# A change to a kernel

A Trainium2 kernel in Tile. Each change is traced through the code before it is run; then its result is given, and at the end why.

## The inputs

From the reference program:

~~~python
D_MODEL = 1024
BATCH = 1
SEQ = 1024
DEPTH = 1
CHUNK = 64
D_MIX = D_MODEL
ATTN_HEADS = 8
ATTN_KV_HEADS = 2
HEAD_DIM = 64
ATTN_GROUP = ATTN_HEADS // ATTN_KV_HEADS
WINDOW = 128
WIN_CHUNKS = WINDOW // CHUNK
BAND = (WIN_CHUNKS + 1) * CHUNK
D_ATTN = ATTN_HEADS * HEAD_DIM
D_KV = ATTN_KV_HEADS * HEAD_DIM
POOL_WINDOWS = (2, 4, 8, 16)
POOL_GROUPS = len(POOL_WINDOWS)
D_POOL = D_MIX - D_ATTN
POOL_GROUP_DIM = D_POOL // POOL_GROUPS
D_IN = D_ATTN + 2 * D_KV + D_POOL
REL_BUCKETS = 32
REL_MAX_DIST = 128
PEER_KEYS = 128
PEER_EXPERTS = PEER_KEYS * PEER_KEYS
PEER_HEADS = 8
PEER_TOPK = 16
PEER_QDIM = 256
PEER_HALF = PEER_QDIM // 2
PEER_TOKEN_BLOCK = 128
EPS = 1e-6
NEG_INF = -1e30
kernel_name = "hybrid_swa_pool_peer_block"
_drawn_inputs = setup_inputs
def setup_inputs(seed: int = 0) -> dict:
    key = jax.random.key(seed)
    ks = jax.random.split(key, 15)
    n = jax.random.normal
    L = DEPTH
    return {
        "x": n(ks[0], (BATCH, SEQ, D_MODEL), jnp.float32),
        "norm1_g": 1.0 + 0.02 * n(ks[1], (L, D_MODEL), jnp.float32),
        "w_in": n(ks[2], (L, D_MODEL, D_IN), jnp.float32) * D_MODEL ** -0.5,
        "q_norm_g": 1.0 + 0.02 * n(ks[3], (L, HEAD_DIM), jnp.float32),
        "k_norm_g": 1.0 + 0.02 * n(ks[4], (L, HEAD_DIM), jnp.float32),
        "attn_sinks": 0.5 * n(ks[5], (L, ATTN_HEADS), jnp.float32),
        "rel_bias": 0.5 * n(ks[6], (REL_BUCKETS, ATTN_HEADS), jnp.float32),
        "pool_w": n(ks[7], (L, POOL_GROUPS, POOL_GROUP_DIM, POOL_GROUP_DIM), jnp.float32) * POOL_GROUP_DIM ** -0.5,
        "pool_scale": 1.0 + 0.02 * n(ks[8], (L, D_POOL), jnp.float32),
        "w_out": n(ks[9], (L, D_MIX, D_MODEL), jnp.float32) * D_MIX ** -0.5,
        "norm2_g": 1.0 + 0.02 * n(ks[10], (L, D_MODEL), jnp.float32),
        "peer_wq": n(ks[11], (L, D_MODEL, PEER_HEADS * PEER_QDIM), jnp.float32) * D_MODEL ** -0.5,
        "peer_subkeys": n(ks[12], (L, PEER_HEADS, 2, PEER_KEYS, PEER_HALF), jnp.float32) * PEER_HALF ** -0.5,
        "peer_u": n(ks[13], (L, PEER_EXPERTS, D_MODEL), jnp.float32) * D_MODEL ** -0.5,
        "peer_v": n(ks[14], (L, PEER_EXPERTS, D_MODEL), jnp.float32) * (PEER_HEADS * PEER_TOPK) ** -0.5,
    }
def setup_inputs(seed=0):
    import zlib
    import numpy as np
    out = dict(_drawn_inputs(seed))
    spreads = {}
    factors = {'norm1_g': 4.596,
     'q_norm_g': 8.0,
     'k_norm_g': 8.0,
     'attn_sinks': 8.0,
     'pool_scale': 15.73,
     'norm2_g': 64.0,
     'rel_bias': 4.738}
    for name, (base, spread) in spreads.items():
        noise = np.random.default_rng([zlib.crc32(name.encode()), seed]).standard_normal(out[name].shape)
        drawn = base * np.exp(spread * noise) if base else spread * noise
        out[name] = __import__('jax').numpy.asarray(drawn.astype(out[name].dtype))
    for name, factor in factors.items():
        out[name] = (out[name] * factor).astype(out[name].dtype)
    return out
~~~

## The kernel

This version passes the check below. Lines that stand in the diff are not repeated here, as marked.

~~~python
from contextlib import ExitStack
import numpy as np
import concourse.bass as bass
# ... lines 4 to 9 stand in the diff
AF = mybir.ActivationFunctionType
OP = mybir.AluOpType
AX = mybir.AxisListType
T, D, P = 1024, 1024, 128
NT = T // P
DC = D // P
HEADS, HD = 8, 64
WINDOWS = (2, 4, 8, 16)
KEYS, PH, TOPK = 128, 8, 16
NEXP = KEYS * KEYS
# ... lines 20 to 29 stand in the diff
    edges = np.array([8, 12, 16, 23, 32, 46, 64, 91])
    large = 7 + (n[:, None] >= edges[None, :]).sum(1)
    bucket = np.where(rel > 0, 16, 0) + np.where(n < 8, n, np.minimum(large, 15))
    hot = (np.arange(32)[:, None] == bucket[None, :]).astype(np.float32)
    t = np.arange(P)
    band = np.zeros((P, 3, 4, P), np.float32)
    for g, w in enumerate(WINDOWS):
        lag = t[None, :] - t[:, None]
        here = (lag >= 0) & (lag < w)
        band[:, 0, g] = here / np.float32(w)
        band[:, 1, g] = ((lag + P) < w) / np.float32(w)
        band[:, 2, g] = here / np.minimum(t + 1, w).astype(np.float32)[None, :]
        for b in (0, 2):
            band[:, b, g] -= np.eye(P, dtype=np.float32)
    iot = np.broadcast_to(np.arange(16, dtype=np.float32)[:, None], (16, 16)).reshape(1, 256)
    return {
        "hot": hot,
# ... lines 47 to 76 stand in the diff
    kg = const("kg", [P, HD], a["k_g"])
    late = {}
    def late_consts():
        late["band"] = const("band", [P, 3, 4, P], a["band"].rearrange("p (a g t) -> p a g t", a=3, g=4))
        late["poolw"] = const("poolw", [P, 4, P], a["pool_w"].rearrange("g c d -> c g d"))
# ... lines 82 to 108 stand in the diff
                                                     ap=[[RW, P], [1, 256]]))
# ... lines 110 to 132 stand in the diff
        V.tensor_tensor(qn.rearrange("p (h d) -> p h d", d=HD), yq.rearrange("p (h d) -> p h d", d=HD),
                        rq[:, 0:8, None].to_broadcast([P, 8, HD]), op=OP.mult)
        kn = W.tile([P, 128], F32, name="kn")
        k3 = kn.rearrange("p (h d) -> p h d", d=HD)
        V.tensor_tensor(k3, ykv[:, :128].rearrange("p (h d) -> p h d", d=HD),
                        rq[:, 8:10, None].to_broadcast([P, 2, HD]), op=OP.mult)
        V.tensor_tensor(k3, k3, gqk[:, None, :].to_broadcast([P, 2, HD]), op=OP.mult)
        yield
        p = ps()
        for g in range(4):
            E.transpose(p[:, g * P:(g + 1) * P], qn[:, g * P:(g + 1) * P], ident)
        qT = W.tile([P, 4, P], F32, name="w2", bufs=6)
        S.activation(qT.rearrange("p g t -> p (g t)"), p, AF.Copy)
        p = ps()
        E.transpose(p[:, :P], kn, ident)
# ... lines 148 to 154 stand in the diff
        kTs = (carry.get("kT"), kT)
        vs = (carry.get("ykv"), ykv)
        for gp in range(2):
            for j in range(2):
                p = ps().rearrange("p (g k) -> p g k", g=2)
                for g in range(2):
                    for b in blks:
                        E.matmul(p[:, g, b * P:(b + 1) * P], qT[j * 64:(j + 1) * 64, 2 * gp + g, :],
                                 kTs[b][j * 64:(j + 1) * 64, :], start=True, stop=True)
                V.scalar_tensor_tensor(prob[:, j, 2 * gp:2 * gp + 2, c0:], p[:, :, c0:], 0.125,
# ... lines 165 to 177 stand in the diff
            S.activation(pr[:, h, :], pr[:, h, :], AF.Exp, bias=neg[:, h:h + 1], accum_out=den[:, h:h + 1])
        yield
        yield
        V.tensor_tensor(den[:, :8], den[:, :8], den[:, 8:16], op=OP.add)
# ... lines 182 to 188 stand in the diff
                for g in range(4):
# ... lines 190 to 199 stand in the diff
        ypp = carry.get("yp")
        for g in range(4):
            E.matmul(pd[:, g * P:(g + 1) * P], yp[:, g * P:(g + 1) * P], band[:, 2 if i == 0 else 0, g, :],
                     start=True, stop=(i == 0))
            if i:
                E.matmul(pd[:, g * P:(g + 1) * P], ypp[96:128, g * P:(g + 1) * P], band[96:128, 1, g, :],
                         start=False, stop=True)
        dT = W.tile([P, 512], F32, name="w2", bufs=6)
        S.activation(dT, pd, AF.Copy)
        yield
        pg = ps()
        for g in range(4):
            E.matmul(pg[:, g * P:(g + 1) * P], poolw[:, g, :], dT[:, g * P:(g + 1) * P], start=True, stop=True)
        for g in range(4):
            S.activation(cT[:, 4 + g, :], pg[:, g * P:(g + 1) * P], AF.Copy, scale=pscale[:, g:g + 1])
# ... lines 215 to 220 stand in the diff
        V.tensor_tensor(cand[:, :, :64].rearrange("p h (a b) -> p h a b", a=4),
                        v4[:, :, 0, 0:4, None].to_broadcast([P, PH, 4, 16]),
                        v4[:, :, 1, None, :].to_broadcast([P, PH, 4, 16]), op=OP.add)
        V.tensor_tensor(cand[:, :, 64:].rearrange("p h (a b) -> p h a b", a=12),
                        v4[:, :, 0, 4:, None].to_broadcast([P, PH, 12, 4]),
                        v4[:, :, 1, None, 0:4].to_broadcast([P, PH, 12, 4]), op=OP.add)
        ixf = W.tile([P, PH, 2, 16], F16, name="ixf", bufs=1)
        V.tensor_copy(ixf.rearrange("p h s j -> p (h s j)"), ix.rearrange("p a j -> p (a j)"))
        yield
        best = W.tile([P, PH, 16], F32, name="best", bufs=1)
        pos = W.tile([P, PH, 16], U32, name="pos", bufs=1)
        for h in range(PH):
            top16(cand[:, h, :], best[:, h, :], pos[:, h, :], CW)
            if h % 2:
                yield
        flat = lambda t: t.rearrange("p h r -> p (h r)")
        sh = W.tile([P, 2, 128], U32, name="sh", bufs=1)
        V.tensor_scalar(sh[:, 0, :], flat(pos), 4, None, op0=OP.logical_shift_right)
# ... lines 239 to 256 stand in the diff
                V.tensor_tensor(hit[:, :, :n, :], hit[:, :, :n, :], hit[:, :, n:2 * n, :], op=OP.add)
# ... lines 258 to 431 stand in the diff
    g = {k: np.asarray(v) for k, v in inputs.items()}
    cc = np.ascontiguousarray
    x = g["x"][0]
    order = [h for q in range(4) for h in (q, q + 4)]
    w_in = g["w_in"][0]
    w_q = w_in[:, :512].reshape(D, HEADS, HD)[:, order].reshape(D, 512)
# ... lines 438 to 443 stand in the diff
        "g1": cc(g["norm1_g"][0].reshape(DC, P).T),
        "w_in": cc(np.concatenate([w_q, w_in[:, 512:]], axis=1)),
        "q_g": rep(g["q_norm_g"][0]),
        "k_g": rep(g["k_norm_g"][0]),
        "sinks": rep(g["attn_sinks"][0]),
        "rel_bias": cc(g["rel_bias"]),
        "pool_w": cc(g["pool_w"][0]),
        "pool_scale": cc(g["pool_scale"][0].reshape(4, P).T),
        "w_out": cc(np.concatenate([w_oa, w_out[512:]], axis=0)),
# ... lines 453 to 460 stand in the diff
    a = {k: nc.dram_tensor(k, v.shape, mybir.dt.from_np(v.dtype), kind="ExternalInput").ap()
         for k, v in arrays.items()}
    a["out"] = nc.dram_tensor("out", (T, D), F32, kind="ExternalOutput").ap()
    with tile.TileContext(nc) as tc, ExitStack() as ctx:
        body(tc, ctx, a)
    r = _run(nc, [arrays], core_ids=[0])
    return r.results[0]["out"].reshape(1, T, D)
~~~

## The check

Each version is built for the chip and then run in the instruction-level simulator with its race detector on. The run must end, and the outputs must be finite and agree with the reference within bounds. A version can fail by a data race, a semaphore race, a deadlock, NaN or inf, wrong values, a read of memory that it has not written, or a refusal by the build. The simulator fills memory that was never written with NaN and refuses most reads of bytes that still belong to an earlier tile. Tile gives a tile its slot at its first write; tiles of one tag take their slots in the order in which the code first writes them, while other ready work may be reordered; a deadlock over slots is found when the kernel is built.

## Change 1, to the kernel above

~~~diff
--- before.py
+++ after.py
@@ -4,6 +4,8 @@
 import concourse.tile as tile
 from concourse import mybir
 F32 = mybir.dt.float32
+F32R = mybir.dt.float32r
+BF16 = mybir.dt.bfloat16
 F16 = mybir.dt.float16
 I32 = mybir.dt.int32
 U32 = mybir.dt.uint32
@@ -20,10 +22,20 @@
 EPS = 1e-6
 NEG = -1e30
 LOW = -3.0e38
+COUNTS = (60, 110, 53)
+EARLY = 0.8
 RW = 384
 CW = 112
 GROUP = 2
+GATHERED = (0, 6, 7)
+DENSE = (1, 2, 3, 4, 5)
+ND = len(DENSE)
+DT = ND * P
+NH = DT // 2
 GBUFS = 5
+CHUNK = 4
+TCH = 32
+NTC = DT // TCH
 def shape_consts():
     rel = np.arange(RW) - 255
     n = np.abs(rel)
@@ -47,30 +59,100 @@
         "band": band.reshape(P, 3 * 4 * P),
         "ident": np.eye(P, dtype=np.float32),
         "iot": np.ascontiguousarray(np.broadcast_to(iot, (P, 256))),
+        "iote": np.ascontiguousarray(np.broadcast_to(
+            np.arange(P, dtype=np.float32)[None, :, None], (P, P, 8))).reshape(P, P * 8),
     }
 def body(tc, ctx, a):
     nc = tc.nc
     DR = ctx.enter_context(tc.tile_pool(name="dram", bufs=1, space=bass.MemoryType.DRAM))
     C = ctx.enter_context(tc.tile_pool(name="consts", bufs=1))
     G = ctx.enter_context(tc.tile_pool(name="gather", bufs=GBUFS))
+    PS = ctx.enter_context(tc.tile_pool(name="psum", bufs=1, space=bass.MemoryType.PSUM))
+    V, S, E, Q = nc.vector, nc.scalar, nc.tensor, nc.gpsimd
+    pools = {}
+    def ps():
+        return PS.tile([P, 512], F32, name="ps", bufs=6)
+    x1d = DR.tile([T, D], F32, name="x1d")
+    h2d = DR.tile([T, D], F32, name="h2d")
+    h2Td = DR.tile([ND, P, D], F32, name="h2Td")
+    gd = DR.tile([KEYS // CHUNK, P, NTC, CHUNK, TCH], F32, name="gd")
+    EX = {}
+    out = a["out"]
+    gathers = [(i, s, k) for i in GATHERED for s in range(2) for k in range(128)]
+    tabs = (a["u"], a["v"])
+    st = {"issued": 0, "done": 0, "credit": 0.0}
+    rows = {}
+    def issue(upto):
+        while st["issued"] < min(upto, len(gathers)):
+            i, s, k = gathers[st["issued"]]
+            if i not in EX:
+                return
+            r = G.tile([P, D], F32, name="row")
+            Q.indirect_dma_start(out=r, out_offset=None, in_=tabs[s],
+                                 in_offset=bass.IndirectOffsetOnAxis(ap=EX[i][0][:, k:k + 1], axis=0))
+            rows[st["issued"]] = r
+            st["issued"] += 1
+    def gather_step():
+        n = st["done"]
+        if n >= len(gathers) or gathers[n][0] not in EX:
+            return False
+        i, s, k = gathers[n]
+        if k == 0:
+            tmp = G.tile([P, D], F32, name="row")
+            nc.sync.dma_start(tmp, (x1d if s else h2d)[i * P:(i + 1) * P, :])
+            st["vec"] = PS.tile([P, D], F32, name="vec")
+            S.activation(st["vec"], tmp, AF.Copy)
+            if s == 0:
+                st["act"] = G.tile([P, P], F32, name="act", bufs=2)
+        issue(n + GBUFS - 1)
+        r = rows.pop(n)
+        vec = st["vec"]
+        if s == 0:
+            V.scalar_tensor_tensor(r, r, 1.0, vec, op0=OP.mult, op1=OP.mult, accum_out=st["act"][:, k:k + 1])
+            if k == P - 1:
+                gl = G.tile([P, P], F32, name="act", bufs=2)
+                S.activation(gl, st["act"], AF.Gelu)
+                V.tensor_tensor(gl, gl, EX[i][1], op=OP.mult)
+                st["gl"] = gl
+        else:
+            V.scalar_tensor_tensor(vec, r, st["gl"][:, k:k + 1], vec, op0=OP.mult, op1=OP.add)
+            if k == P - 1:
+                o = G.tile([P, D], F32, name="row")
+                S.activation(o, vec, AF.Copy)
+                nc.sync.dma_start(out[i * P:(i + 1) * P, :], o)
+        st["done"] += 1
+        return True
+    def flow(x):
+        st["credit"] += x
+        while st["credit"] >= 1:
+            st["credit"] -= 1
+            if not gather_step():
+                st["credit"] = 0.0
+    with ExitStack() as c1:
+        front(tc, c1, a, locals())
+    with ExitStack() as c2:
+        back(tc, c2, a, locals())
+    while gather_step():
+        pass
+def front(tc, ctx, a, env):
+    nc = tc.nc
+    C, PS, DR, EX, ps, flow = (env[k] for k in ("C", "PS", "DR", "EX", "ps", "flow"))
+    x1d, h2d, h2Td, gd = (env[k] for k in ("x1d", "h2d", "h2Td", "gd"))
+    V, S, E, Q = nc.vector, nc.scalar, nc.tensor, nc.gpsimd
     W = ctx.enter_context(tc.tile_pool(name="work", bufs=2))
-    PS = ctx.enter_context(tc.tile_pool(name="psum", bufs=8, space=bass.MemoryType.PSUM))
-    ctx.enter_context(tc.manual_schedule())
-    V, S, E, Q = nc.vector, nc.scalar, nc.tensor, nc.gpsimd
-    def ps():
-        return PS.tile([P, 512], F32, name="ps")
-    def const(name, shape, src, dt=F32, eng=None):
-        t = C.tile(shape, dt, name=name)
-        (eng or nc.sync).dma_start(t, src)
+    def const(name, shape, src, dt=F32):
+        t = W.tile(shape, dt, name=name, bufs=1)
+        nc.sync.dma_start(t, src)
         return t
-    def wload(src, name="w"):
-        t = W.tile([P, DC, 512], F32, name="w")
+    def wload(src, name):
         n = src.shape[1]
+        t = W.tile([P, DC, 256], F32, name=name, bufs=2)
         nc.sync.dma_start(t[:, :, :n], src.rearrange("(c p) n -> p c n", p=P))
         return t
+    def wchunks(src):
+        return [src[:, c:c + 256] for c in range(0, src.shape[1], 256)]
     ident = const("ident", [P, P], a["ident"])
     g1c = const("g1c", [P, DC], a["g1"])
-    hot = const("hot", [32, RW], a["hot"])
     relb = const("relb", [32, HEADS], a["rel_bias"])
     sinkb = const("sinkb", [P, HEADS], a["sinks"])
     qg = const("qg", [P, HD], a["q_g"])
@@ -82,27 +164,32 @@
         late["pscale"] = const("pscale", [P, 4], a["pool_scale"])
         late["g2b"] = const("g2b", [P, D], a["g2"])
         late["skT"] = const("skT", [P, 2 * PH, KEYS], a["skT"].rearrange("h d n -> d h n"))
-        late["iotf"] = const("iotf", [P, 256], a["iot"])
-        t = C.tile([P, 256], F16, name="iot")
-        V.tensor_copy(t, late["iotf"])
-        late["iot"] = t
-    half = C.tile([P, 16], F32, name="half")
+        f = W.tile([P, D], F32, name="h2", bufs=1)
+        nc.sync.dma_start(f[:, :256], a["iot"])
+        late["iot"] = W.tile([P, 256], F16, name="iot", bufs=1)
+        V.tensor_copy(late["iot"], f[:, :256])
+        f = W.tile([P, D], F32, name="h2", bufs=1)
+        nc.sync.dma_start(f, a["iote"])
+        late["iote"] = W.tile([P, P, 8], BF16, name="iote", bufs=1)
+        V.tensor_copy(late["iote"].rearrange("p e t -> p (e t)"), f)
+    half = W.tile([P, 16], F32, name="half", bufs=1)
     V.memset(half, -0.5)
-    gqk = C.tile([P, HD], F32, name="gqk")
+    gqk = W.tile([P, HD], F32, name="gqk", bufs=1)
     V.tensor_mul(gqk, qg, kg)
-    bias = C.tile([P, HEADS, 256], F32, name="bias")
+    bias = W.tile([P, HEADS, 256], F32, name="bias", bufs=1)
     def make_bias():
-        rep = W.tile([P, D], F32, name="junk", bufs=1)[0:32, :].rearrange("p (h n) -> p h n", h=HEADS)
+        rep = W.tile([P, 2048], F32, name="prob", bufs=1)[0:32, :D].rearrange("p (h n) -> p h n", h=HEADS)
         for h in range(HEADS):
             V.tensor_copy(rep[:, h, :], relb[:, h:h + 1].to_broadcast([32, P]))
+        hot = W.tile([P, 512], F32, name="w2", bufs=6)
+        nc.sync.dma_start(hot[0:32, :RW], a["hot"])
         skew = DR.tile([HEADS, P * (RW + 1)], F32, name="skew")
         for h in range(HEADS):
             p = ps()
-            E.matmul(p[:, :RW], rep[:, h, :], hot, start=True, stop=True)
+            E.matmul(p[:, :RW], rep[:, h, :], hot[0:32, :RW], start=True, stop=True)
             tr = W.tile([P, 512], F32, name="w2", bufs=6)
             S.activation(tr[:, :RW], p[:, :RW], AF.Copy)
-            nc.sync.dma_start(
-                skew[h].rearrange("(p c) -> p c", c=RW + 1)[:, :RW], tr[:, :RW])
+            nc.sync.dma_start(skew[h].rearrange("(p c) -> p c", c=RW + 1)[:, :RW], tr[:, :RW])
         for h in range(HEADS):
             src = skew[h]
             nc.sync.dma_start(bias[:, h, :], bass.AP(tensor=src.tensor, offset=src.offset + 127,
@@ -110,23 +197,19 @@
         V.memset(bias[0:64, :, 192:256], NEG)
         V.memset(bias[64:128, :, 0:64], NEG)
     def rpow(ss, n, scale):
-        r = W.tile([P, 16], F32, name="rs", bufs=8)
+        r = W.tile([P, 16], F32, name="rs", bufs=10)
         V.tensor_scalar(r[:, :n], ss, scale, EPS, op0=OP.mult, op1=OP.add)
-        r2 = W.tile([P, 16], F32, name="rs", bufs=8)
+        r2 = W.tile([P, 16], F32, name="rs", bufs=10)
         Q.tensor_tensor(r2[:, :n], r[:, :n], half[:, :n], op=OP.pow)
         return r2
-    x_nat = a["x"]
-    h2d = DR.tile([T, D], F32, name="h2d")
-    x1d = DR.tile([T, D], F32, name="x1d")
     carry = {}
-    EX = {}
-    def attn(i, rstd, yq, ykv, yp, xt):
-        sq = W.tile([P, D], F32, name="junk", bufs=1)[:, :640]
+    def attn(i, yq, ykv, yp):
+        sq = W.tile([P, 2048], F32, name="prob", bufs=1)
         S.activation(sq[:, :512], yq, AF.Square)
-        S.activation(sq[:, 512:], ykv[:, :128], AF.Square)
-        yield
-        ss = W.tile([P, 16], F32, name="rs", bufs=8)
-        V.tensor_reduce(ss[:, :10], sq.rearrange("p (h d) -> p h d", d=HD), AX.X, OP.add)
+        S.activation(sq[:, 512:640], ykv[:, :128], AF.Square)
+        yield
+        ss = W.tile([P, 16], F32, name="rs", bufs=10)
+        V.tensor_reduce(ss[:, :10], sq[:, :640].rearrange("p (h d) -> p h d", d=HD), AX.X, OP.add)
         rq = rpow(ss[:, :10], 10, 1.0 / HD)
         yield
         qn = W.tile([P, 512], F32, name="w2", bufs=6)
@@ -148,7 +231,7 @@
         kT = W.tile([P, P], F32, name="kT", bufs=3)
         S.activation(kT, p[:, :P], AF.Copy)
         yield
-        prob = W.tile([P, 2, 4, 256], F32, name="prob", bufs=1)
+        prob = W.tile([P, 2048], F32, name="prob", bufs=1).rearrange("p (j g k) -> p j g k", j=2, g=4)
         b4 = bias.rearrange("p (j g) k -> p j g k", j=2)
         c0 = 128 if i == 0 else 0
         blks = (1,) if i == 0 else (0, 1)
@@ -165,13 +248,13 @@
                                        b4[:, j, 2 * gp:2 * gp + 2, c0:], op0=OP.mult, op1=OP.add)
                 yield
         pr = prob.rearrange("p j g k -> p (j g) k")[:, :, c0:]
-        mx = W.tile([P, 16], F32, name="rs", bufs=8)
+        mx = W.tile([P, 16], F32, name="rs", bufs=10)
         V.tensor_reduce(mx[:, :8], pr, AX.X, OP.max)
         V.tensor_tensor(mx[:, :8], mx[:, :8], sinkb, op=OP.max)
-        neg = W.tile([P, 16], F32, name="rs", bufs=8)
+        neg = W.tile([P, 16], F32, name="rs", bufs=10)
         V.tensor_scalar(neg[:, :8], mx[:, :8], -1.0, None, op0=OP.mult)
         V.tensor_tensor(neg[:, 8:16], sinkb, mx[:, :8], op=OP.subtract)
-        den = W.tile([P, 16], F32, name="rs", bufs=8)
+        den = W.tile([P, 16], F32, name="rs", bufs=10)
         yield
         S.activation(den[:, 8:16], neg[:, 8:16], AF.Exp)
         for h in range(8):
@@ -182,7 +265,7 @@
         V.reciprocal(den[:, :8], den[:, :8])
         V.tensor_tensor(pr, pr, den[:, :8, None].to_broadcast([P, 8, 256 - c0]), op=OP.mult)
         yield
-        po = ps()
+        pTs = {}
         for j in range(2):
             for b in blks:
                 p = ps()
@@ -190,10 +273,14 @@
                     E.transpose(p[:, g * P:(g + 1) * P], prob[:, j, g, b * P:(b + 1) * P], ident)
                 pT = W.tile([P, 512], F32, name="w2", bufs=6)
                 S.activation(pT, p, AF.Copy)
-                E.matmul(po[j * 64:(j + 1) * 64, :], vs[b][:, 128 + j * 64:128 + (j + 1) * 64], pT,
+                pTs[j, b] = pT
+                yield
+        po = ps()
+        for j in range(2):
+            for b in blks:
+                E.matmul(po[j * 64:(j + 1) * 64, :], vs[b][:, 128 + j * 64:128 + (j + 1) * 64], pTs[j, b],
                          start=(b == blks[0]), stop=(b == 1))
-                yield
-        cT = W.tile([P, DC, P], F32, name="cT", bufs=GROUP)
+        cT = W.tile([P, DC, P], F32, name="T8", bufs=2)
         S.activation(cT[:, 0:4, :].rearrange("p g t -> p (g t)"), po, AF.Copy)
         band, poolw, pscale = late["band"], late["poolw"], late["pscale"]
         pd = ps()
@@ -215,6 +302,88 @@
         carry["kT"], carry["ykv"], carry["yp"] = kT, ykv, yp
         carry["cT", i] = cT
         yield
+    def stage1(tiles):
+        xs, xts, rs = {}, {}, {}
+        for i in tiles:
+            xs[i] = W.tile([P, D], F32, name="x", bufs=GROUP)
+            nc.sync.dma_start(xs[i], a["x"][i * P:(i + 1) * P, :])
+            xts[i] = W.tile([P, DC, P], F32, name="T8", bufs=2)
+            nc.sync.dma_start(xts[i], a["xT"].rearrange("(c p) t -> p c t", p=P)[:, :, i * P:(i + 1) * P])
+        wi = wchunks(a["w_in"])
+        wt = [wload(wi[0], "w1"), wload(wi[1], "w1")]
+        for i in tiles:
+            junk = W.tile([P, 2048], F32, name="prob", bufs=1)[:, :D]
+            ss = W.tile([P, 16], F32, name="rs", bufs=10)
+            S.activation(junk, xs[i], AF.Square, accum_out=ss[:, :1])
+            for d in range(DC):
+                S.activation(xts[i][:, d, :], xts[i][:, d, :], AF.Copy, scale=g1c[:, d:d + 1])
+            r = rpow(ss[:, :1], 1, 1.0 / D)
+            rs[i] = W.tile([P, 1], F32, name="rstd", bufs=2 * GROUP)
+            V.tensor_copy(rs[i], r[:, :1])
+            yield
+        if tiles[0] == 0:
+            make_bias()
+            late_consts()
+        Y = {i: (W.tile([P, 512], F32, name="yq", bufs=GROUP), W.tile([P, 256], F32, name="ykv", bufs=GROUP + 1),
+                 W.tile([P, 512], F32, name="yp", bufs=GROUP + 1)) for i in tiles}
+        where = ((0, 0), (0, 256), (1, 0), (2, 0), (2, 256))
+        for c in range(5):
+            w = wt.pop(0)
+            for i in tiles:
+                p = ps()
+                for d in range(DC):
+                    E.matmul(p[:, :256], xts[i][:, d, :], w[:, d, :], start=(d == 0), stop=(d == DC - 1))
+                b, o = where[c]
+                S.activation(Y[i][b][:, o:o + 256], p[:, :256], AF.Copy, scale=rs[i])
+                yield
+            if c + 2 < 5:
+                wt.append(wload(wi[c + 2], "w1"))
+        wo = wchunks(a["w_out"])
+        wt = [wload(wo[0], "w1"), wload(wo[1], "w1")]
+        for i in tiles:
+            yield from attn(i, *Y[i])
+        cTs = {i: carry.pop(("cT", i)) for i in tiles}
+        for c in range(4):
+            w = wt.pop(0)
+            for i in tiles:
+                p = ps()
+                for k in range(DC):
+                    E.matmul(p[:, :256], cTs[i][:, k, :], w[:, k, :], start=(k == 0), stop=(k == DC - 1))
+                yield
+                V.tensor_tensor(xs[i][:, c * 256:(c + 1) * 256], p[:, :256], xs[i][:, c * 256:(c + 1) * 256],
+                                op=OP.add)
+            if c + 2 < 4:
+                wt.append(wload(wo[c + 2], "w1"))
+        for m, i in enumerate(tiles):
+            nc.sync.dma_start(x1d[i * P:(i + 1) * P, :], xs[i])
+            junk = W.tile([P, 2048], F32, name="prob", bufs=1)[:, :D]
+            ss = W.tile([P, 16], F32, name="rs", bufs=10)
+            S.activation(junk, xs[i], AF.Square, accum_out=ss[:, :1])
+            yield
+            r = rpow(ss[:, :1], 1, 1.0 / D)
+            yield
+            h2 = W.tile([P, D], F32, name="h2", bufs=1)
+            V.scalar_tensor_tensor(h2, xs[i], r[:, 0:1], late["g2b"], op0=OP.mult, op1=OP.mult)
+            if i in GATHERED:
+                nc.sync.dma_start(h2d[i * P:(i + 1) * P, :], h2)
+            yield
+            h2T = W.tile([P, DC, P], F32, name="h2T", bufs=2)
+            for hf in range(2):
+                p = ps()
+                for d in range(4):
+                    E.transpose(p[:, d * P:(d + 1) * P], h2[:, (hf * 4 + d) * P:(hf * 4 + d + 1) * P], ident)
+                S.activation(h2T[:, hf * 4:hf * 4 + 4, :], p.rearrange("p (d t) -> p d t", d=4), AF.Copy)
+            if i in DENSE:
+                nc.sync.dma_start(h2Td[DENSE.index(i)], h2T.rearrange("p c t -> p (c t)"))
+            carry["h2T", i] = h2T
+            yield
+    def top16(src, val, ind, n):
+        V.max(val[:, 0:8], src)
+        V.max_index(ind[:, 0:8], val[:, 0:8], src)
+        rest = W.tile([P, 128], F32, name="rest", bufs=2)
+        V.match_replace(rest[:, :n], val[:, 0:8], src, LOW)
+        V.max(val[:, 8:16], rest[:, :n])
+        V.max_index(ind[:, 8:16], val[:, 8:16], rest[:, :n])
     def topk(i, vv, ix):
         v4 = vv.rearrange("p (h s) j -> p h s j", s=2)
         cand = W.tile([P, PH, CW], F32, name="cand", bufs=1)
@@ -239,18 +408,17 @@
         V.tensor_scalar(sh[:, 1, :], flat(pos), 2, None, op0=OP.logical_shift_right)
         ij = W.tile([P, 2, 128], F16, name="ij", bufs=1)
         V.scalar_tensor_tensor(ij[:, 0, :], sh[:, 1, :], -12.0, sh[:, 0, :], op0=OP.add, op1=OP.max)
-        st = W.tile([P, 128], F32, name="st", bufs=1)
-        V.tensor_scalar(st, ij[:, 0, :], 4.0, 48.0, op0=OP.mult, op1=OP.add)
-        V.scalar_tensor_tensor(st, ij[:, 0, :], 16.0, st, op0=OP.mult, op1=OP.min)
-        V.tensor_tensor(ij[:, 1, :], flat(pos), st, op=OP.subtract)
-        yield
-        iot = late["iot"]
-        e12 = W.tile([P, 2, 128], F16, name="e12", bufs=1)
+        tm = W.tile([P, 128], F32, name="tm", bufs=1)
+        V.tensor_scalar(tm, ij[:, 0, :], 4.0, 48.0, op0=OP.mult, op1=OP.add)
+        V.scalar_tensor_tensor(tm, ij[:, 0, :], 16.0, tm, op0=OP.mult, op1=OP.min)
+        V.tensor_tensor(ij[:, 1, :], flat(pos), tm, op=OP.subtract)
+        yield
+        e12 = W.tile([P, 2, 128], F32, name="e12", bufs=1)
         for s in range(2):
             hit = W.tile([P, PH, 16, 16], F16, name="hit", bufs=1)
             sel = ij[:, s, :].rearrange("p (h r) -> p h r", h=PH)
             V.tensor_tensor(hit, sel[:, :, None, :].to_broadcast([P, PH, 16, 16]),
-                            iot.rearrange("p (i r) -> p i r", i=16)[:, None, :, :].to_broadcast([P, PH, 16, 16]),
+                            late["iot"].rearrange("p (i r) -> p i r", i=16)[:, None, :, :].to_broadcast([P, PH, 16, 16]),
                             op=OP.is_equal)
             V.tensor_tensor(hit, hit, ixf[:, :, s, :, None].to_broadcast([P, PH, 16, 16]), op=OP.mult)
             for n in (8, 4, 2):
@@ -258,174 +426,225 @@
             V.tensor_tensor(e12[:, s, :].rearrange("p (h r) -> p h r", h=PH), hit[:, :, 0, :], hit[:, :, 1, :],
                             op=OP.add)
             yield
-        idx = W.tile([P, 128], I32, name="idx", bufs=NT)
-        V.scalar_tensor_tensor(idx, e12[:, 0, :], float(KEYS), e12[:, 1, :], op0=OP.mult, op1=OP.add)
-        gate = W.tile([P, PH, 16], F32, name="gate", bufs=NT)
+        keep = i in GATHERED
+        gate = (C if keep else W).tile([P, PH, 16], F32, name=f"gate{i}" if keep else "gate", bufs=1)
         V.tensor_tensor(gate, best, best[:, :, 0:1].to_broadcast([P, PH, 16]), op=OP.subtract)
+        if keep:
+            idx = C.tile([P, 128], I32, name=f"idx{i}", bufs=1)
+            V.scalar_tensor_tensor(idx, e12[:, 1, :], float(KEYS), e12[:, 0, :], op0=OP.mult, op1=OP.add)
         yield
         S.activation(gate, gate, AF.Exp)
         yield
-        sm = W.tile([P, 16], F32, name="rs", bufs=8)
+        sm = W.tile([P, 16], F32, name="rs2", bufs=2)
         V.tensor_reduce(sm[:, :8], gate, AX.X, OP.add)
         V.reciprocal(sm[:, :8], sm[:, :8])
         V.tensor_tensor(gate, gate, sm[:, :8, None].to_broadcast([P, PH, 16]), op=OP.mult)
-        EX[i] = (idx, gate.rearrange("p h r -> p (h r)"))
-        yield
-    def top16(src, val, ind, n):
-        V.max(val[:, 0:8], src)
-        V.max_index(ind[:, 0:8], val[:, 0:8], src)
-        rest = W.tile([P, 128], F32, name="rest", bufs=2)
-        V.match_replace(rest[:, :n], val[:, 0:8], src, LOW)
-        V.max(val[:, 8:16], rest[:, :n])
-        V.max_index(ind[:, 8:16], val[:, 8:16], rest[:, :n])
-    def phase_a(tiles):
-        n = len(tiles)
-        xs, xts, rs = {}, {}, {}
-        for i in tiles:
-            xs[i] = W.tile([P, D], F32, name="x", bufs=GROUP)
-            nc.sync.dma_start(xs[i], x_nat[i * P:(i + 1) * P, :])
-            xts[i] = W.tile([P, DC, P], F32, name="xT", bufs=GROUP)
-            nc.sync.dma_start(xts[i], a["xT"].rearrange("(c p) t -> p c t", p=P)[:, :, i * P:(i + 1) * P])
-        wts = {}
-        wts[0] = wload(a["w_in"][:, 0:512])
-        for i in tiles:
-            junk = W.tile([P, D], F32, name="junk", bufs=1)
-            ss = W.tile([P, 16], F32, name="rs", bufs=8)
-            S.activation(junk, xs[i], AF.Square, accum_out=ss[:, :1])
-            r = rpow(ss[:, :1], 1, 1.0 / D)
-            rs[i] = W.tile([P, 1], F32, name="rstd", bufs=2 * GROUP)
-            V.tensor_copy(rs[i], r[:, :1])
-            yield
-        if tiles[0] == 0:
-            make_bias()
-            late_consts()
-        Y = {i: [None] * 3 for i in tiles}
-        names = ("yq", "ykv", "yp")
-        widths = (512, 256, 512)
-        starts = (0, 512, 768)
-        for c in range(3):
-            w = wts[c]
-            if c < 2:
-                wts[c + 1] = wload(a["w_in"][:, starts[c + 1]:starts[c + 1] + widths[c + 1]])
-            for d in range(DC):
-                V.tensor_scalar(w[:, d, :widths[c]], w[:, d, :widths[c]], g1c[:, d:d + 1], None, op0=OP.mult)
-                if d % 2:
-                    yield
-            for i in tiles:
-                p = ps()
-                for d in range(DC):
-                    E.matmul(p[:, :widths[c]], xts[i][:, d, :], w[:, d, :widths[c]], start=(d == 0), stop=(d == DC - 1))
-                y = W.tile([P, widths[c]], F32, name=names[c], bufs=GROUP + (c > 0))
-                S.activation(y, p[:, :widths[c]], AF.Copy, scale=rs[i])
-                Y[i][c] = y
-                yield
-        wo = [wload(a["w_out"][:, 0:512]), wload(a["w_out"][:, 512:])]
-        for i in tiles:
-            yield from attn(i, rs[i], *Y[i], xs[i])
-        for i in tiles:
-            cT = carry.pop(("cT", i))
-            for hf in range(2):
-                p = ps()
-                for k in range(DC):
-                    E.matmul(p, cT[:, k, :], wo[hf][:, k, :], start=(k == 0), stop=(k == DC - 1))
-                yield
-                V.tensor_tensor(xs[i][:, hf * 512:(hf + 1) * 512], p, xs[i][:, hf * 512:(hf + 1) * 512], op=OP.add)
-            nc.sync.dma_start(x1d[i * P:(i + 1) * P, :], xs[i])
-            yield
-        h2T = W.tile([P, DC, GROUP * P], F32, name="h2T", bufs=1)
-        wq = {0: wload(a["wq"][:, 0:512]), 1: wload(a["wq"][:, 512:1024])}
-        for m, i in enumerate(tiles):
-            junk = W.tile([P, D], F32, name="junk", bufs=1)
-            ss = W.tile([P, 16], F32, name="rs", bufs=8)
-            S.activation(junk, xs[i], AF.Square, accum_out=ss[:, :1])
-            yield
-            r = rpow(ss[:, :1], 1, 1.0 / D)
-            yield
-            h2 = W.tile([P, D], F32, name="h2", bufs=1)
-            V.scalar_tensor_tensor(h2, xs[i], r[:, 0:1], late["g2b"], op0=OP.mult, op1=OP.mult)
-            nc.sync.dma_start(h2d[i * P:(i + 1) * P, :], h2)
-            yield
-            for hf in range(2):
-                p = ps()
-                for d in range(4):
-                    E.transpose(p[:, d * P:(d + 1) * P], h2[:, (hf * 4 + d) * P:(hf * 4 + d + 1) * P], ident)
-                S.activation(h2T[:, hf * 4:hf * 4 + 4, m * P:(m + 1) * P], p.rearrange("p (d t) -> p d t", d=4), AF.Copy)
-            yield
+        if keep:
+            EX[i] = (idx, gate.rearrange("p h r -> p (h r)"))
+        else:
+            p = ps()
+            for s in range(2):
+                E.transpose(p[:, s * P:(s + 1) * P], e12[:, s, :], ident)
+            E.transpose(p[:, 2 * P:3 * P], gate.rearrange("p h r -> p (h r)"), ident)
+            ekT = W.tile([P, 2, P], BF16, name="ekT", bufs=3)
+            S.activation(ekT.rearrange("p s t -> p (s t)"), p[:, :2 * P], AF.Copy)
+            gT = W.tile([P, P], F32, name="gT", bufs=3)
+            S.activation(gT, p[:, 2 * P:3 * P], AF.Copy)
+            carry["G", i] = (ekT, gT)
+        yield
+    def stage2(tiles):
+        wqs = wchunks(a["wq"])
+        wt = [wload(wqs[0], "wb"), wload(wqs[1], "wb")]
         vv = {i: W.tile([P, 2 * PH, 16], F32, name="vv", bufs=GROUP) for i in tiles}
         ix = {i: W.tile([P, 2 * PH, 16], U32, name="ix", bufs=GROUP) for i in tiles}
-        for c in range(4):
-            qT = W.tile([P, 4, GROUP * P], F32, name="qT2", bufs=1)
-            w = wq[c]
-            for u in range(4):
-                p = ps()
-                for d in range(DC):
-                    E.matmul(p[:, :n * P], w[:, d, u * P:(u + 1) * P], h2T[:, d, :n * P],
-                             start=(d == 0), stop=(d == DC - 1))
-                S.activation(qT[:, u, :n * P], p[:, :n * P], AF.Copy)
-                yield
-            if c + 2 < 4:
-                wq[c + 2] = wload(a["wq"][:, (c + 2) * 512:(c + 3) * 512])
+        for c in range(8):
+            qT = W.tile([P, 2, GROUP, P], F32, name="s2", bufs=3)
+            w = wt.pop(0)
+            p = ps()
+            for u in range(2):
+                for m, i in enumerate(tiles):
+                    for d in range(DC):
+                        E.matmul(p[:, (u * 2 + m) * P:(u * 2 + m + 1) * P], w[:, d, u * P:(u + 1) * P],
+                                 carry["h2T", i][:, d, :], start=(d == 0), stop=(d == DC - 1))
+            S.activation(qT.rearrange("p u m t -> p (u m t)"), p, AF.Copy)
+            if c + 2 < 8:
+                wt.append(wload(wqs[c + 2], "wb"))
+            yield
+            p = ps()
             for m, i in enumerate(tiles):
-                p = ps()
-                for u in range(4):
-                    E.matmul(p[:, u * KEYS:(u + 1) * KEYS], qT[:, u, m * P:(m + 1) * P],
-                             late["skT"][:, c * 4 + u, :], start=True, stop=True)
-                sc = W.tile([P, 4, KEYS], F32, name="sc", bufs=2)
-                S.activation(sc.rearrange("p u n -> p (u n)"), p, AF.Copy)
-                yield
-                for u in range(4):
-                    top16(sc[:, u, :], vv[i][:, c * 4 + u, :], ix[i][:, c * 4 + u, :], KEYS)
+                for u in range(2):
+                    E.matmul(p[:, (m * 2 + u) * KEYS:(m * 2 + u + 1) * KEYS], qT[:, u, m, :],
+                             late["skT"][:, c * 2 + u, :], start=True, stop=True)
+            sc = W.tile([P, 512], F32, name="s2", bufs=3)
+            S.activation(sc, p, AF.Copy)
+            yield
+            for m, i in enumerate(tiles):
+                for u in range(2):
+                    top16(sc[:, (m * 2 + u) * KEYS:(m * 2 + u + 1) * KEYS], vv[i][:, c * 2 + u, :],
+                          ix[i][:, c * 2 + u, :], KEYS)
                     yield
         for i in tiles:
             yield from topk(i, vv[i], ix[i])
-    out = a["out"]
-    gathers = [(i, s, k) for i in range(NT) for s in range(2) for k in range(128)]
-    rows = {}
-    state = {"n": 0}
-    tabs = (a["u"], a["v"])
-    def issue(upto):
-        while state["n"] < min(upto, len(gathers)):
-            i, s, k = gathers[state["n"]]
-            r = G.tile([P, D], F32, name="row")
-            Q.indirect_dma_start(out=r, out_offset=None, in_=tabs[s],
-                                 in_offset=bass.IndirectOffsetOnAxis(ap=EX[i][0][:, k:k + 1], axis=0))
-            rows[state["n"]] = r
-            state["n"] += 1
+    def gates(i):
+        j = DENSE.index(i)
+        ekT, gT = carry["G", i]
+        for q in range(P // TCH):
+            sg = W.tile([P, KEYS, TCH], F32, name="stage", bufs=1)
+            for r in range(TCH // 8):
+                t0 = q * TCH + r * 8
+                ob = []
+                for s in range(2):
+                    o = W.tile([P, P, 8], BF16, name=f"ob{s}", bufs=1)
+                    V.tensor_tensor(o, ekT[:, s, None, t0:t0 + 8].to_broadcast([P, P, 8]), late["iote"],
+                                    op=OP.is_equal)
+                    ob.append(o.rearrange("p e t -> p t e"))
+                yield
+                o1 = W.tile([P, 8, P], F32, name="of1", bufs=1)
+                S.activation(o1, ob[0], AF.Copy)
+                o2 = W.tile([P, 8, P], F32, name="of2", bufs=1)
+                V.tensor_tensor(o2, ob[1], gT[:, t0:t0 + 8, None].to_broadcast([P, 8, P]), op=OP.mult)
+                yield
+                for h in range(2):
+                    p = ps()
+                    for t in range(4):
+                        E.matmul(p[:, t * KEYS:(t + 1) * KEYS], o1[:, h * 4 + t, :], o2[:, h * 4 + t, :],
+                                 start=True, stop=True)
+                    S.activation(sg[:, :, r * 8 + h * 4:r * 8 + h * 4 + 4], p.rearrange("p (t e) -> p e t", t=4),
+                                 AF.Copy)
+                yield
+            nc.sync.dma_start(gd[:, :, j * (P // TCH) + q].rearrange("c p e t -> p c (e t)"),
+                              sg.rearrange("p (c e) t -> p c (e t)", e=CHUNK))
+            yield
+    def chain(gens):
+        for g in gens:
+            yield from g
+    def merge(parts, tick):
+        parts = [[g, n, 0] for g, n in parts]
+        total = max(n for _, n, _ in parts)
+        for s in range(total):
+            for part in parts:
+                while part[2] * total < (s + 1) * part[1]:
+                    part[2] += 1
+                    next(part[0], None)
+            flow(tick)
+        for part in parts:
+            for _ in part[0]:
+                pass
     groups = [list(range(g, g + GROUP)) for g in range(0, NT, GROUP)]
-    for _ in phase_a(groups[0]):
-        pass
-    steps = 256 * GROUP
-    gen = None
-    made = 0
-    for n, (i, s, k) in enumerate(gathers):
-        if n % steps == 0:
-            g = n // steps
-            gen = phase_a(groups[g + 1]) if g + 1 < len(groups) else iter(())
-            made = 0
-        pos = n % steps
-        while made < (pos + 1) * 150 // int(steps * 0.93) and next(gen, "end") != "end":
-            made += 1
-        if pos > int(steps * 0.96):
-            for _ in gen:
-                pass
-        if s == 0 and k == 0:
-            h2 = W.tile([P, D], F32, name="gh2", bufs=1)
-            nc.scalar.dma_start(h2, h2d[i * P:(i + 1) * P, :])
-            acc = W.tile([P, D], F32, name="acc", bufs=1)
-            nc.scalar.dma_start(acc, x1d[i * P:(i + 1) * P, :])
-            act = W.tile([P, 128], F32, name="act")
-        issue(n + GBUFS)
-        r = rows.pop(n)
-        if s == 0:
-            V.scalar_tensor_tensor(r, r, 1.0, h2, op0=OP.mult, op1=OP.mult, accum_out=act[:, k:k + 1])
-            if k == 127:
-                gl = W.tile([P, 128], F32, name="gl")
-                S.activation(gl, act, AF.Gelu)
-                V.tensor_tensor(gl, gl, EX[i][1], op=OP.mult)
-        else:
-            V.scalar_tensor_tensor(acc, r, gl[:, k:k + 1], acc, op0=OP.mult, op1=OP.add)
-            if k == 127:
-                nc.sync.dma_start(out[i * P:(i + 1) * P, :], acc)
+    n1, n2, ng = COUNTS
+    with tc.manual_schedule():
+        merge([(stage1(groups[0]), n1)], 0)
+        for k in range(len(groups)):
+            parts = [(stage2(groups[k]), n2)]
+            if k + 1 < len(groups):
+                parts.append((stage1(groups[k + 1]), n1))
+            if k:
+                ds = [i for i in groups[k - 1] if i in DENSE]
+                if ds:
+                    parts.append((chain([gates(i) for i in ds]), ng * len(ds)))
+            merge(parts, EARLY)
+def back(tc, ctx, a, env):
+    nc = tc.nc
+    PS, ps, flow, st, gathers = (env[k] for k in ("PS", "ps", "flow", "st", "gathers"))
+    x1d, h2Td, gd, out = (env[k] for k in ("x1d", "h2Td", "gd", "out"))
+    V, S, E, Q = nc.vector, nc.scalar, nc.tensor, nc.gpsimd
+    B = ctx.enter_context(tc.tile_pool(name="dense", bufs=1, reuse_waits="tile"))
+    ctx.enter_context(tc.manual_schedule())
+    NCH = KEYS // CHUNK
+    raw, us, vs, gts = {}, {}, {}, {}
+    def load(kind, b):
+        t = B.tile([P, D], F32, name="raw", bufs=3)
+        nc.sync.dma_start(t, (a["uT"][b].rearrange("p c e -> p (c e)") if kind == "u"
+                              else a["v"][b * KEYS:(b + 1) * KEYS, :]))
+        raw[kind, b] = t
+    def split(kind, b):
+        t = raw.pop((kind, b))
+        hi = B.tile([P, D], F32R, name=kind + "h", bufs=2 if kind == "u" else CHUNK)
+        lo = B.tile([P, D], F32R, name=kind + "l", bufs=2 if kind == "u" else CHUNK)
+        S.activation(hi, t, AF.Copy)
+        Q.tensor_tensor(lo, t, hi, op=OP.subtract)
+        (us if kind == "u" else vs)[b] = (hi, lo)
+    def gload(c):
+        g = B.tile([P, NTC, CHUNK, TCH], F32, name="g", bufs=2)
+        nc.sync.dma_start(g.rearrange("p n e t -> p (n e t)"), gd[c].rearrange("p n e t -> p (n e t)"))
+        gts[c] = g
+    hh = B.tile([P, DC, DT], F32R, name="hh")
+    hl = B.tile([P, DC, DT], F32R, name="hl")
+    acc = B.tile([P, ND, D], F32, name="acc")
+    for j in range(ND):
+        t = B.tile([P, D], F32, name="raw", bufs=3)
+        nc.sync.dma_start(t, h2Td[j])
+        t3 = t.rearrange("p (c n) -> p c n", c=DC)
+        S.activation(hh[:, :, j * P:(j + 1) * P], t3, AF.Copy)
+        V.tensor_tensor(hl[:, :, j * P:(j + 1) * P], t3, hh[:, :, j * P:(j + 1) * P], op=OP.subtract)
+    gload(0)
+    load("u", 0)
+    split("u", 0)
+    for j, i in enumerate(DENSE):
+        nc.sync.dma_start(acc[:, j, :], x1d[i * P:(i + 1) * P, :])
+    ws = {}
+    rate = (len(gathers) - st["done"]) / (KEYS * 12.0)
+    pace = lambda us_: flow(rate * us_)
+    def u_block(b):
+        if b + 1 < KEYS:
+            load("u", b + 1)
+        load("v", b)
+        uh, ul = (t.rearrange("p (c e) -> p c e", c=DC) for t in us.pop(b))
+        if b % CHUNK == 0 and b // CHUNK + 1 < NCH:
+            gload(b // CHUNK + 1)
+        pa = []
+        for n in range(2):
+            p = ps()
+            for k, (l, r) in enumerate(((uh, hh), (uh, hl), (ul, hh))):
+                for d in range(DC):
+                    E.matmul(p[:, :NH], l[:, d, :], r[:, d, n * NH:(n + 1) * NH],
+                             start=(k == 0 and d == 0), stop=(k == 2 and d == DC - 1))
+            pa.append(p)
+        pace(2)
+        if b + 1 < KEYS:
+            split("u", b + 1)
+        g = gts[b // CHUNK]
+        wr = B.tile([P, DT], F32, name="wr", bufs=2)
+        wh = B.tile([P, DT], F32R, name="wh", bufs=CHUNK + 1)
+        wl = B.tile([P, DT], F32R, name="wl", bufs=CHUNK + 1)
+        hn = NTC // 2
+        for n in range(2):
+            S.activation(pa[n][:, :NH], pa[n][:, :NH], AF.Gelu)
+        pace(1)
+        for n in range(2):
+            V.tensor_tensor(wr[:, n * NH:(n + 1) * NH].rearrange("p (n t) -> p n t", t=TCH),
+                            pa[n][:, :NH].rearrange("p (n t) -> p n t", t=TCH),
+                            g[:, n * hn:(n + 1) * hn, b % CHUNK, :], op=OP.mult)
+        split("v", b)
+        S.activation(wh, wr, AF.Copy)
+        pace(3)
+        V.tensor_tensor(wl, wr, wh, op=OP.subtract)
+        ws[b] = (wh, wl)
+    def v_chunk(c):
+        blocks = range(c * CHUNK, (c + 1) * CHUNK)
+        for j in range(ND):
+            for hf in range(2):
+                p = ps()
+                for m, b in enumerate(blocks):
+                    wh, wl = ws[b]
+                    vh, vl = vs[b]
+                    for k, (l, r) in enumerate(((wh, vh), (wl, vh), (wh, vl))):
+                        E.matmul(p, l[:, j * P:(j + 1) * P], r[:, hf * 512:(hf + 1) * 512],
+                                 start=(m == 0 and k == 0), stop=(m == CHUNK - 1 and k == 2))
+                pace(2.4)
+                V.tensor_tensor(acc[:, j, hf * 512:(hf + 1) * 512], p, acc[:, j, hf * 512:(hf + 1) * 512], op=OP.add)
+        for b in blocks:
+            ws.pop(b)
+            vs.pop(b)
+        gts.pop(c)
+    for c in range(NCH):
+        for b in range(c * CHUNK, (c + 1) * CHUNK):
+            u_block(b)
+            if b % CHUNK == 0 and c:
+                v_chunk(c - 1)
+    v_chunk(NCH - 1)
+    for j, i in enumerate(DENSE):
+        nc.sync.dma_start(out[i * P:(i + 1) * P, :], acc[:, j, :])
 def kernel(**inputs):
     import concourse.bacc as _bacc
     from concourse.bass_utils import run_bass_kernel_spmd as _run
@@ -438,6 +657,8 @@
     w_out = g["w_out"][0]
     w_oa = w_out[:512].reshape(HEADS, HD, D)[order].reshape(512, D)
     rep = lambda v: cc(np.broadcast_to(v.reshape(1, -1), (P, v.size)))
+    u4 = g["peer_u"][0].reshape(KEYS, KEYS, D)
+    v4 = g["peer_v"][0].reshape(KEYS, KEYS, D)
     arrays = {
         "x": cc(x),
         "xT": cc(x.T),
@@ -453,8 +674,9 @@
         "g2": rep(g["norm2_g"][0]),
         "wq": cc(g["peer_wq"][0]),
         "skT": cc(g["peer_subkeys"][0].reshape(2 * PH, KEYS, P).transpose(0, 2, 1)),
-        "u": cc(g["peer_u"][0]),
-        "v": cc(g["peer_v"][0]),
+        "u": cc(u4.transpose(1, 0, 2).reshape(NEXP, D)),
+        "v": cc(v4.transpose(1, 0, 2).reshape(NEXP, D)),
+        "uT": cc(u4.reshape(KEYS, KEYS, DC, P).transpose(1, 3, 2, 0)),
     }
     arrays.update(shape_consts())
     nc = _bacc.Bacc("TRN2", target_bir_lowering=False, num_devices=1)
~~~

### Trace

1. The hunks, in order.
   - Constants: `DENSE` has five tiles, `DT`=640, `NH`=320, `CHUNK`=4, `TCH`=32, `NTC`=20.
   - `body`: PSUM tags `ps` (6 slots) and `vec` (2 banks, 1 slot). G tags `row` (5) and `act` (2). DRAM tiles `x1d`, `h2d`, `h2Td`, `gd`. `gather_step` and `flow` are new.
   - `front`: constants move into W. Tags are merged: `prob`, `h2`, `T8`, `w2`. `po` moves behind the transposes.
   - `stage1` and `stage2` replace `phase_a`, and `gates` is new. `merge` interleaves them.
   - `back`: dense pool B with `raw` 3, `uh/ul` 2, `vh/vl` 4, `g` 2, `wr` 2, `wh/wl` 5, plus `hh`, `hl`, `acc`.
   - `kernel`: `u` and `v` are transposed and `uT` is added.

2. PSUM space. `ps` takes 6 banks of 2 KiB. `vec` is [128,1024] fp32, 4 KiB, so 2 banks. The total is 8, exactly full. The gather's vector op reads `r` from SBUF and `vec` from PSUM, so it has one PSUM tensor input, within the Trainium skill's PSUM rule.

3. Front SBUF, in bytes.
   - G: 20480+1024. C: six tiles of 512 = 3072. Together 24576.
   - Constants: 1120 + 23072 (`band`, `poolw`, `pscale`, `g2b`, `skT`, `iot`, `iote`) + 8512 (`half`, `gqk`, `bias`). Running total 57280.
   - Stage 1 with `wb` and `rest`: `x` 8192, `T8` 8192, `w1` 16384, `wb` 16384, `prob` 8192, `rs` 640, `rstd` 128, `yq` 4096, `ykv` 3072, `yp` 6144, `h2` 4096, `h2T` 8192, `kn` 1024, `w2` 12288, `kT` 1536, `rest` 1024 = 99584. Running total 156864.
   - Stage 2 and topk: 26240. Running total 183104.
   - Gates: `stage` 16384, `ob0/ob1` 4096, `of1/of2` 8192 = 28672. Total 211776.
   - About 212,800 bytes are usable, so about 1,000 remain. On the printed lines it fits.

4. Back SBUF. 12288+16384+32768+20480+20480+20480+20480+5120+12800+12800 = 174080, plus 24576 of C and G = 198656. It fits.

5. Does `h2T` (2 slots) trap stage 1 of the next group? Stage 2 uses `h2T` only in its 8-trip loop, with 2+4 yields per trip: 48 steps. At step 48 of 110, stage 1 has advanced about 26 of 60, while its `h2T` write comes near its end. The readers precede it in code.

6. `ekT/gT`, 3 slots. At k=1 tiles 1, 2, 3 are live. At k=2 the tile-4 pair takes tile 1's slot. The tile-5 pair needs tile 2's. `gates(2)` yields 4·(4·3+1)=52 times and ends near step 55. The tile-5 topk ends near step 70. The order is right.

7. The `row` tag, 5 slots. At k=0 of a half, rows n..n+2 are outstanding, `tmp` is the fourth, and `issue(n+4)` adds row n+3 as the fifth. At the last k, rows n..n+3 plus `o` make five. In `act`, `act` and `gl` alternate over two slots. No trap there.

8. `w2` in attention: `qn`, `qT` and four `pT` fill 6, and `dT` reuses a released one. In `make_bias`, `hot` stays live while eight `tr` pass through the other five; slots come from a free pool, so this is no obstacle.

9. Index layouts. `idx` = e2·128+e1, and `u`, `v` are stored as `transpose(1, 0, 2)`, so the row is e2·128+e1. `uT[b]` is [p, c, e1] with b=e2. In gates, `o1` (e1) is stationary and `o2` (e2) moving, giving [e1, e2], and `gd` is split over e2 in fours. `g[:, n * hn:(n + 1) * hn, b % CHUNK, :]` covers 10·32=320 tokens. These agree. One-hot values up to 127 are exact in bf16.

10. Back, u side. `split("u", b+1)` comes after the matmuls of block b; two slots hold b and b+1. `raw` has 3 slots: in block b, `u b+1` and `v b` are loaded, and both are split in the same block. This closes.

11. Back, v side. How many `vh` tiles are live? `split` gives `bufs=2 if kind == "u" else CHUNK`, so 4. Blocks 0 to 3 write `vh(0..3)`, filling them. The driver runs `u_block(b)` and only then `if b % CHUNK == 0 and c: v_chunk(c - 1)`. So `u_block(4)` precedes `v_chunk(0)`, and `u_block(4)` contains `split("v", 4)`, a fifth `vh` and a fifth `vl`. `wh` and `wl` have `CHUNK + 1` for the same situation; the v tiles do not.

12. Could the engines work around it? The section is under `tc.manual_schedule()`, taken here as code order on each engine.
    - ScalarE in block 4: Gelu twice, then `S.activation(hi, t, AF.Copy)` for `vh(4)`, then `S.activation(wh, wr, AF.Copy)`. The `vh(4)` write needs a released slot. `vh(0)` is released only after its last reader, the matmul of `v_chunk(0)` at j=4, hf=1. All four old tiles are read there.
    - TensorE can start `v_chunk(0)`, since its operands from blocks 0..3 exist and block 4's `pa` banks are drained. It produces ten `p` tiles, and `ps` has six slots. The seventh needs a VectorE add into `acc` to finish.
    - VectorE has `V.tensor_tensor(wl, wr, wh, op=OP.subtract)` of block 4 ahead of every one of those adds. That waits for `wh(4)`, which sits behind `vh(4)` on the strict-FIFO ScalarE queue.
    - The cycle is: `vh(4)` → last matmuls of chunk 0 → `ps` slot → add into `acc` → `wl(4)` → `wh(4)` → `vh(4)`. Nothing breaks it. The `lo` tile on GpSimd, `vl(4)`, meets the same shortage.

13. Other places in back. `g` has 2 slots. Block 4 issues `gload(2)` while `g(0)` and `g(1)` are held, but `g(0)`'s last reader is block 3's multiply, earlier in code, so that slot is free. `wh` with 5 slots holds 0..4 and then `v_chunk(0)` frees four. Only the v tiles are one short.

14. Weighing. The first fault met is the slot cycle on `vh`/`vl` at block 4. It follows from counts (5 live, 4 slots; 10 PSUM tiles, 6 slots) and does not depend on timing. The narrow front SBUF margin is a lesser chance of refusal, and a scheduler that hoists `v_chunk(0)` ahead of the split is the chance of passing. The forecast is a deadlock, most likely found when the kernel is built.

Verdict before the run: it deadlocks (chance of passing: 13 in 100).

### Result

The version deadlocked.

~~~text
DeadlockException: Deadlock detected!
Tile vh_8831 (needed by I-8833, InstActivation from kernel.py::564) is waiting for a slot of tag 'vh' (without tag= or offset=, a tile's tag is its name) of pool 'dense' (bufs=4); all of that tag's slots are held by vh_8510, vh_8591, vh_8672, vh_8753.
Tile raw_9098 (needed by I-9099, InstDMACopy from kernel.py::557) is waiting for a slot of tag 'raw' (without tag= or offset=, a tile's tag is its name) of pool 'dense' (bufs=3); all of that tag's slots are held by raw_8761, raw_9022, raw_9024.
Tile ps_8951 (needed by I-8952, InstMatmult from kernel.py::632) is waiting for a slot of tag 'ps' (without tag= or offset=, a tile's tag is its name) of pool 'psum' (bufs=6); all of that tag's slots are held by ps_8842, ps_8861, ps_8880, ps_8899, ps_8913, ps_8932.
If the tiles on a line above must be live at the same time, raise bufs= for their tag or give some of them another tag.
  line 686, in kernel: with tile.TileContext(nc) as tc, ExitStack() as ctx:
~~~

## Trying a fix

Step 11 found it: five `vh` tiles, four slots. `vh_8831` is block 4's tile, while `vh_8510` to `vh_8753` belong to blocks 0 to 3. Step 12's cycle covers the six held `ps` slots; `raw_9098` only queues behind the unsplit v tile. Both `vh` and `vl` need `CHUNK + 1` slots.

~~~diff
--- before.py
+++ after.py
@@ -560,6 +560,6 @@
     def split(kind, b):
         t = raw.pop((kind, b))
-        hi = B.tile([P, D], F32R, name=kind + "h", bufs=2 if kind == "u" else CHUNK)
-        lo = B.tile([P, D], F32R, name=kind + "l", bufs=2 if kind == "u" else CHUNK)
+        hi = B.tile([P, D], F32R, name=kind + "h", bufs=2 if kind == "u" else CHUNK + 1)
+        lo = B.tile([P, D], F32R, name=kind + "l", bufs=2 if kind == "u" else CHUNK + 1)
         S.activation(hi, t, AF.Copy)
         Q.tensor_tensor(lo, t, hi, op=OP.subtract)
~~~

Block 4 takes the fifth slot of both tags, and `v_chunk(0)`, next in code, releases four before blocks 5 to 8 need them; the same count holds for every chunk. The two slots add 8192 bytes, so the back phase needs 206848 of about 212,800 by the trace's totals. The `raw`, `uh`, `g`, `wh` and `ps` counts close. What remains is a fault that only execution shows, such as a race or wrong values in the much rewritten dense path. Chance of passing: 80 in 100.

The patched version passed the check.

The pass confirms that fifth slots for `vh` and `vl` remove the deadlock; as both lines changed together, neither was tested alone. Nothing was run on a chip. The patch cures the fault and keeps the written order and the overlap of block 4 with chunk 0. It gives up 8192 bytes of SBUF. The reading of `raw_9098` is likely, since a message names holders and not their blocks. No other printed place needs mending.

## Why change 1 failed

The rule has two halves. The message states the first: a tile's first write needs a slot, and every slot of the tag is held. The second, that each engine keeps the written order under `manual_schedule()`, is inferred, and both runs fit it. Nothing protected these lines before the change, since the earlier kernel had neither `split` nor a chunk pipeline.

On a chip. The build stops while the instructions are being ordered, so no program exists and nothing reaches a chip.

The trace in hindsight. The forecast of a deadlock was right, and by the real cause. Steps 11 and 12 decide the case, and they hold.

Step 3's sum recounts to 211776 bytes, leaving about 1,000. The patched version passes, so the doubt about the front's space is settled.

Step 12 took `manual_schedule()` to mean code order on each engine, which was an assumption. The result fits it, and the hoisting by the scheduler that step 14 allowed for did not save the version.

To carry over. When a software-pipelined loop writes the next chunk's first tile before the code that consumes the previous chunk, count that tag's live tiles as chunk size plus one. If the slots are one short, follow each engine's written order, PSUM slots included, to see whether the release can ever come.
